# A change to a kernel

A Trainium2 kernel in raw Bass. Each change is traced through the code before it is run; then its result is given, and at the end why.

## The inputs

From the reference program:

~~~python
D_MODEL = 1024
BATCH = 1
SEQ = 512
DEPTH = 2
MIX_WIDTH = 2 * D_MODEL
HEAD_DIM = 64
BLOCK = 128
SWA_HEADS = (MIX_WIDTH // 4) // HEAD_DIM
SWA_KV_HEADS = SWA_HEADS // 4
SWA_WINDOW = 128
FOX_HEADS = (MIX_WIDTH // 4) // HEAD_DIM
SSM_HEAD_DIM = 64
SSM_HEADS = (MIX_WIDTH // 2) // SSM_HEAD_DIM
SSM_GROUPS = 2
SSM_STATE = 128
SSM_CONV = 4
SSM_CHUNK = 128
MEM_TOKENS = 256
MEM_HEADS = 4
MEM_HEAD_DIM = D_MODEL // MEM_HEADS
ROPE_THETA = 10000.0
EPS = 1e-6
NEG_INF = -1e30
SWA_W = SWA_HEADS * HEAD_DIM
SWA_KV_W = SWA_KV_HEADS * HEAD_DIM
FOX_W = FOX_HEADS * HEAD_DIM
SSM_W = SSM_HEADS * SSM_HEAD_DIM
SSM_BC_W = SSM_GROUPS * SSM_STATE
SSM_CONV_W = SSM_W + 2 * SSM_BC_W
IN_SPLITS = (SWA_W, SWA_KV_W, SWA_KV_W, SWA_W,
             FOX_W, FOX_W, FOX_W, FOX_HEADS, FOX_W,
             SSM_W, SSM_CONV_W, SSM_HEADS)
IN_W = SWA_W + 2 * SWA_KV_W + SWA_W + 4 * FOX_W + FOX_HEADS + SSM_W + SSM_CONV_W + SSM_HEADS
GRID_W = 64
CTX_LEN = 256
NA_HEADS = 6
def setup_inputs(seed=0):
    out = dict(first_inputs(seed))
    for name, value in second_inputs(seed + 1).items():
        if name != "x":
            out[name + "_2"] = value
    return out
def setup_inputs(seed=0):
    import zlib
    import numpy as np
    out = dict(_drawn_inputs(seed))
    spreads = {}
    factors = {'swa_sinks': 8.0,
     'ssm_norm_w': 2.934,
     'norm_xq_w': 8.0,
     'norm_mem_w': 8.0,
     'ctx_2': 2.879,
     'na_q_norm_2': 8.0,
     'na_k_norm_2': 8.0,
     'na_rpb_2': 6.704,
     'hg_norm_2': 2.961}
    for name, (base, spread) in spreads.items():
        noise = np.random.default_rng([zlib.crc32(name.encode()), seed]).standard_normal(out[name].shape)
        drawn = base * np.exp(spread * noise) if base else spread * noise
        out[name] = jnp.asarray(drawn.astype(out[name].dtype))
    for name, factor in factors.items():
        out[name] = (out[name] * factor).astype(out[name].dtype)
    return out
~~~

## The kernel

This version passes the check below. Parts that the changes do not touch are left out, as marked.

~~~python
import concourse.bass as bass
from concourse import mybir
from contextlib import ExitStack
import numpy as np
P = 128
D_MODEL, SEQ, DEPTH, MEM, CTX = 1024, 512, 2, 256, 256
KT = D_MODEL // P
ALL = SEQ + CTX
HD = 64
EPS = 1e-6
NEG = -1e30
GRID, NA_COLS, RPB_ROWS = 64, 16, 15
# ... lines 13 to 16 left out
C_IDENT, C_ONES, C_HEADS, C_ROT1, C_ROT2 = 0, 128, 256, 384, 512
# ... lines 18 to 24 left out
N_CONST = C_TOKEN + ALL // P
# ... lines 26 to 35 left out
def build(nc, names, out):
    f32 = mybir.dt.float32
    ALU, ACT, AX = mybir.AluOpType, mybir.ActivationFunctionType, mybir.AxisListType
    T = SEQ
    ctx = ExitStack()
    with ctx:
# ... lines 42 to 51 left out
        const = sb("const", N_CONST)
# ... lines 53 to 57 left out
        cond = sb("cond", 256)
# ... lines 59 to 67 left out
        banks = [ctx.enter_context(nc.psum_tensor(f"bank{i}", [P, 512], f32)) for i in range(6)]
# ... lines 69 to 77 left out
        def sem(name):
            return ctx.enter_context(nc.semaphore(name))
# ... lines 80 to 100 left out
        forget_in = [sem(f"forget_in{n}") for n in range(2)]
        swa_done = sem("swa_done")
        zeros_stored = sem("zeros_stored")
        rows_scaled = sem("rows_scaled")
        rows_added = sem("rows_added")
# ... lines 106 to 111 stand in the diff
        differences_ready = sem("differences_ready")
        key_exp_ready = sem("key_exp_ready")
        level_exp = sem("level_exp")
        scaled_by_pool = sem("scaled_by_pool")
        top_full = sem("top_full")
# ... lines 117 to 124 left out
        full_for_act, full_for_dve = sem("full_for_act"), sem("full_for_dve")
# ... lines 126 to 132 left out
        operand_ready = sem("operand_ready")
# ... lines 134 to 136 left out
        act_input = sem("act_input")
        act_output = sem("act_output")
# ... lines 139 to 176 left out
        class Engine:
            def __init__(self, eng, step):
                self.eng, self.step, self.done, self.awaited = eng, step, {}, {}
            def nth(self, s):
                self.awaited[s.name] = self.awaited.get(s.name, 0) + 1
                return self.awaited[s.name]
# ... lines 183 to 185 left out
            def link(self, ins, s=None, wait=True):
                s = s or self.step
                self.done[s.name] = self.done.get(s.name, 0) + 1
                ins.then_inc(s, 1)
                if wait:
                    self.eng.wait_ge(s, self.done[s.name])
# ... lines 192 to 274 left out
        def _(sp):
# ... lines 276 to 278 left out
            sp.dma_start(const[:, 0:C_LEVEL], names["consts"][:, 0:C_LEVEL]).then_inc(first_consts_in, 16)
# ... lines 280 to 283 left out
            for blk, l, phase in ORDER:
# ... lines 285 to 288 left out
                for n in range(UNITS[phase]):
                    if phase == "na" and n == 6:
# ... lines 291 to 293 left out
                        sp.dma_start(work[:, RPB_AT:RPB_AT + RPB_WIDTH], names["bias"][l]).then_inc(table_in, 16)
                    if unit == RING:
                        sp.dma_start(const[:, C_LEVEL:N_CONST], names["consts"][:, C_LEVEL:N_CONST]).then_inc(rest_in, 16)
# ... lines 297 to 310 left out
                sp.wait_ge(result_ready, f + 1)
                sp.dma_start(out[f * P:(f + 1) * P, :], x[:, f, 0:T]).then_inc(out_done, 16)
            sp.wait_ge(out_done, 16 * KT)
        def par1(l, at, n=1, rows=slice(0, P)):
            return par[rows, l * N_PAR1 + at:l * N_PAR1 + at + n]
# ... lines 316 to 322 stand in the diff
        prev = h_sb[:, 0:3072].rearrange("p (c n) -> p c n", c=3)
        xs_dec = h_sb[:, 3072:4096].rearrange("p (r n) -> p r n", r=2)
        e_off = h_sb[:, 4096:5120].rearrange("p (r n) -> p r n", r=2)
        diff = h_sb[:, 5120:6144].rearrange("p (r n) -> p r n", r=2)
        m_dec = [prob[:, n * T:(n + 1) * T] for n in range(3)] + [levels_sb[:, 0:T]]
        c_off = [probT[:, n * T:(n + 1) * T] for n in range(3)] + [levels_sb[:, T:2 * T]]
        cbm = cpad[:, 0:1024].rearrange("p (g n) -> p g n", g=2)
        gates = flat(11264, T)
        quarter_sums = flat(12288, ALL)
        acs = flat(11776, T)
        gtmp = flat(12288, T)
        tok = small[:, 0:192]
        w_st, chunk_decay = small[:, 192:256], small[:, 256:320]
        a_neg = small[FD, 320:321]
# ... lines 337 to 346 left out
        SPANS = (slice(0, T), slice(T, ALL))
# ... lines 348 to 490 left out
        def pe_second(pe, me, claim, freed, all_read, mm, weights, project, project_tokens, quarter_squares, add_quarters, attention, unit):
            def project2(b, src, reader="act", fresh=False, parts=range(2)):
# ... lines 493 to 495 left out
                for s in parts:
# ... lines 497 to 502 left out
                    ins.then_inc(full_for_act if reader == "act" else full_for_dve, 1)
            def tokens2(b, src, grid=None):
# ... lines 505 to 507 left out
                for j in range(6):
# ... lines 509 to 514 left out
                    if j in (3, 5):
                        ins.then_inc(full_for_act, 1)
# ... lines 517 to 523 left out
            def tile_ready():
                pe.wait_ge(operand_ready, me.nth(operand_ready))
            def hgrn(l):
                hn = head_norm_at(l)
                def head_sums():
                    pe.wait_ge(squares_ready, me.nth(squares_ready))
                    for s in parts_of(l):
                        claim(6 + s, "act")
                        mm(banks[6 + s][:, 0:(T, CTX)[s]], cst(C_HEADS), hn[:, SPANS[s]], True,
                           True).then_inc(full_for_act, 1)
                def turn_keys(i):
                    pe.wait_ge(key_exp_ready, 6 * l + i + 1)
                    for s in range(2):
# ... lines 537 to 542 left out
                        ins.then_inc(full_for_act, 1)
# ... lines 544 to 576 left out
                def outputs(i, ci, made):
# ... lines 578 to 599 left out
                    if d == 1 and ci == N_CH - 1:
                        ins.then_inc(full_for_act, 1)
# ... lines 602 to 636 left out
            def out2(l, head_sums):
# ... lines 638 to 650 left out
                pe.wait_ge(operand_ready, me.nth(operand_ready))
# ... lines 652 to 664 left out
            def experts(both):
                n_tok = 6 if both else 4
                w = weights()
                for s in range(1 + both):
# ... lines 669 to 675 left out
                    ins.then_inc(full_for_act, 1)
                parts_read = freed["act"]
                def turn_tokens(groups):
                    for n in groups:
# ... lines 680 to 684 left out
                        ins.then_inc(full_for_act, 1)
# ... lines 686 to 692 left out
                pe.wait_ge(operand_ready, me.nth(operand_ready))
# ... lines 694 to 701 left out
                pe.wait_ge(operand_ready, me.nth(operand_ready))
# ... lines 703 to 709 left out
                def slot_tokens():
                    pe.wait_ge(one_hot_ready, me.nth(one_hot_ready))
# ... lines 712 to 718 left out
                def turn_rows():
                    at["rows"] = at.get("rows", 0) + 1
                    for n in range(2 * (2 + both)):
# ... lines 722 to 728 left out
                        ins.then_inc(full_for_act, 1)
                    return freed["act"]
                def transpose_one_hots(q):
                    for n in [*(n for n, _ in spread_of(both, q)), *[2] * both]:
# ... lines 733 to 736 left out
                        ins.then_inc(full_for_act, 1)
# ... lines 738 to 747 left out
                def expert_pass(what, operand, rounds, reader, between=None):
                    base = first_bank[what]
                    groups = slot_groups(both)
                    for r in range(rounds):
                        w = []
                        for g, (bank, wide, members) in enumerate(groups):
# ... lines 754 to 766 left out
                            if r == rounds - 1:
                                ins.then_inc(full_for_act if reader == "act" else full_for_dve, 1)
# ... lines 769 to 781 left out
                def transpose_hidden():
                    for n, (m, _, _) in enumerate(slot_groups(both)):
                        pe.wait_ge(operand_ready, me.nth(operand_ready))
# ... lines 785 to 788 left out
                        ins.then_inc(full_for_act, 1)
# ... lines 790 to 845 left out
            def second_layer(l):
                norms()
                def head_sum(n):
                    pe.wait_ge(squares_ready, me.nth(squares_ready))
                    for s in head_parts(l, n):
                        claim(4 + s, "act")
                        mm(banks[4 + s][:, 0:(T, CTX)[s]], cst(C_HEADS), head_sq[n][:, SPANS[s]], True,
                           True).then_inc(full_for_act, 1)
                def rotation(n):
                    pe.wait_ge(head_ready, me.nth(head_ready))
# ... lines 856 to 886 left out
                pe.wait_ge(operand_ready, me.nth(operand_ready))
# ... lines 888 to 901 left out
        def act_second(act, me, A, bank_full, evacuate, squares, quarters, deviations, logs, attention):
            def await_input():
                act.wait_ge(act_input, me.nth(act_input))
            def norms(l, shift, both=True, fresh=True):
# ... lines 906 to 917 left out
                for s in range(1 + both):
                    for k in range(KT):
# ... lines 920 to 924 left out
                        else:
                            me.link(A(o, o, ACT.Identity, bias=modc(l, shift, k, s)), operand_ready, wait=False)
# ... lines 927 to 957 left out
            def key_exponentials(i):
# ... lines 959 to 961 left out
                for c in range(N_CH):
                    cs = slice(c * P, (c + 1) * P)
# ... lines 964 to 980 left out
            def hgrn(l):
# ... lines 982 to 998 left out
                def top_out(i, ci):
# ... lines 1000 to 1005 left out
                    for n, (_, m, early, late) in enumerate(blocks):
                        rows, cols = slice(early, early + m), slice(late, late + m)
# ... lines 1008 to 1035 left out
            def experts(both):
# ... lines 1037 to 1048 left out
                def gathered_out(q):
                    for n in range(6 if both else 4):
                        bank_full()
                        g = slice(4 * (n % 2), 4 * (n % 2) + 4)
                        bank = banks[6 + n % 2][:, :]
# ... lines 1054 to 1077 left out
                def down_out(q, half):
                    cols = slice(half * 512, half * 512 + 512)
# ... lines 1080 to 1097 left out
            def second_layer(l):
                logs()
                norms(l, 0, True, l == 0)
                def head_deviations(n):
                    w = slice(0, width(l) if n < 3 else ALL)
                    for s in head_parts(l, n):
                        bank_full()
                        me.link(A(head_sq[n][:, SPANS[s]], banks[4 + s][:, 0:(T, CTX)[s]], ACT.Ln, scale=1.0 / HD,
                                  bias=EPS), freed_by_act, wait=SPANS[s].stop == w.stop)
                    me.link(A(head_sq[n][:, w], head_sq[n][:, w], ACT.Exp, scale=-0.5), root_ready, wait=False)
                for n in range(9):
# ... lines 1109 to 1119 left out
                    if n < 4:
                        for k in (2 * n, 2 * n + 1):
                            me.link(A(by_rows(h_columns[:, k, :]), by_column(h[:, k, 0:T]), ACT.Copy),
                                    operand_ready if k == KT - 1 else None, wait=False)
# ... lines 1124 to 1156 left out
        def dve_second(dve, me, V, bank_full, await_, norm, attention):
            at = {}
            def modulated(which, both=True):
                for s in range(1 + both):
                    await_(root_ready)
                    for k in range(KT):
                        c = (which * KT + k) * 2 + s
                        me.link(V.scalar_tensor_tensor(out=h[:, k, SPANS[s]], in0=x[:, k, SPANS[s]],
                                                       scalar=mod_a[:, c:c + 1], in1=rstd[:, SPANS[s]], op0=ALU.mult,
                                                       op1=ALU.mult), act_input, wait=k == KT - 1)
# ... lines 1167 to 1176 left out
            def conv(l):
                z, at = conv_in, (1, T + 3)
                me.link(V.memset(z, 0.0))
                for n in range(6):
                    for s in parts_of(l):
                        bank = banks[7][:, 0:(T, CTX)[s]]
                        zz = z[:, at[s]:at[s] + (T, CTX)[s]]
                        await_(conv_full)
# ... lines 1185 to 1200 left out
            def head_norms(l):
                def head_norm(n):
                    await_(root_ready)
# ... lines 1204 to 1211 left out
                for n in range(6):
                    for s in head_parts(l, n):
# ... lines 1214 to 1216 left out
                        bank = banks[6 + s][:, 0:(T, CTX)[s]]
# ... lines 1218 to 1231 left out
            def gates(l):
# ... lines 1233 to 1237 left out
                await_(act_output)
# ... lines 1239 to 1246 left out
                for d in range(2):
                    if d:
                        await_(act_output)
# ... lines 1250 to 1254 left out
                    me.link(V.tensor_tensor(z, b[:, :, :], z, ALU.subtract), wait=False)
                    for n in range(3):
                        me.link(V.tensor_scalar(hg_tmp[(3 * d + n) % 4], b[:, n, :], lb[:, 3 * d + n:3 * d + n + 1], None,
                                                ALU.subtract), act_input, wait=False)
                    for n in range(3):
                        t = b[:, n, :]
                        await_(act_output)
# ... lines 1262 to 1270 left out
            def hgrn(l):
# ... lines 1272 to 1274 left out
                def level(i, n):
                    await_(act_output)
                    me.link(late_queries(V, l, i, n), scaled_ready if n == 6 else None, wait=False)
                def queries(i):
                    await_(act_output)
                    v = q_exp(l, i)[:, w]
                    me.link(V.tensor_tensor(v, v, hg_q[:, PASSES[i][0], w], ALU.mult), wait=False)
                def normed(p):
                    await_(root_ready)
# ... lines 1284 to 1288 left out
                for n in range(7):
                    me.link(level_difference(V, l, 0, n), act_input, wait=False)
# ... lines 1291 to 1293 left out
                for i, (p, d) in enumerate(PASSES):
                    if i < 2:
                        await_(sums_zeroed)
# ... lines 1297 to 1332 left out
            def choose(both):
# ... lines 1334 to 1341 left out
                await_(act_output)
# ... lines 1343 to 1382 left out
            def experts(l, both):
# ... lines 1384 to 1387 left out
                await_(one_hot_read)
# ... lines 1389 to 1399 left out
                for q in range(N_QUADS):
# ... lines 1401 to 1404 left out
                    for m, _, _ in slot_groups(both):
                        await_(act_output)
# ... lines 1407 to 1413 left out
                    if q + 1 < N_QUADS:
                        await_(one_hot_read)
# ... lines 1416 to 1454 left out
        def _(pool):
# ... lines 1456 to 1462 left out
            pool.wait_ge(zeros_stored, 16 * CHUNKS)
# ... lines 1464 to 1527 left out
        def _(pe):
# ... lines 1529 to 1533 left out
            full_sem = {"act": full_for_act, "dve": full_for_dve}
# ... lines 1535 to 1545 left out
            def mm(o, a, b, first, last):
                return nc.tensor.matmul(o, a, b, start=first, stop=last, skip_group_check=True)
            def weights(kt=KT):
                n = unit[0]
                unit[0] += 1
                slot, use, _ = places[n]
                pe.wait_ge(w_loaded[slot], 16 * use)
                return room(slot).rearrange("p (k n) -> p k n", k=kt)
            def project(b, rhs, n, reader="act", some=(0,), pieces=1, freer=None, fresh=False):
                if 0 in some:
                    claim(b, freer or reader)
                for piece in some:
                    w = weights()
                    for k in range(KT):
                        if fresh:
                            pe.wait_ge(operand_ready, me.nth(operand_ready))
# ... lines 1562 to 1576 left out
            def quarter_squares(b, tile, n):
                claim(b, "act")
                for k in range(KT):
                    if k % 2 == 0:
                        pe.wait_ge(squares_ready, me.nth(squares_ready))
                    at = slice(32 * (k % 4), 32 * (k % 4) + 32)
                    ins = mm(banks[b][at, 0:n], cst(C_ONES, 32), tile(k), k < 4, k >= 4)
                ins.then_inc(full_for_act, 1)
            def add_quarters(b, n, at=0):
                pe.wait_ge(quarters_ready, me.nth(quarters_ready))
                claim(b, None)
                mm(banks[b][:, 0:n], cst(C_ONES), quarter_sums[:, at:at + n], True, True).then_inc(full_for_act, 1)
            def in_pieces(n_units, per, rhs, lhs=None, token_major=()):
                for n in range(n_units):
# ... lines 1591 to 1593 left out
                    for piece in range(per):
# ... lines 1595 to 1606 left out
                        if piece == per - 1:
                            ins.then_inc(full_for_act, 1)
                            claim(b, "act")
                        yield
            def attention(units, scores_in, turned, beside=None, out_banks=(6, 7)):
# ... lines 1612 to 1614 left out
                for i in range(len(us) + 2):
# ... lines 1616 to 1632 left out
                    if 1 <= i <= len(us):
                        u = us[i - 1]
                        nb = u["nk"] // P
                        for c in range(0, 2 * nb, 4):
# ... lines 1637 to 1640 left out
                            for j in range(m):
                                s, kb = (c + j) // nb, (c + j) % nb
                                if kb == 0:
                                    pe.wait_ge(prob_ready, me.nth(prob_ready))
                                ins = nc.tensor.transpose(banks[b][:, j * P:(j + 1) * P],
                                                          scores_in(i - 1, s)[:, kb * P:(kb + 1) * P], ident)
                            ins.then_inc(full_for_act, 1)
# ... lines 1648 to 1671 left out
            def first_layer(l):
# ... lines 1673 to 1689 left out
                pe.wait_ge(operand_ready, me.nth(operand_ready))
                attention(swa_units(l), scores_in, turned, in_pieces(17, 2, hk, htok, range(9, 13)))
                all_read("act")
                pe.wait_ge(operand_ready, me.nth(operand_ready))
# ... lines 1694 to 1698 left out
                for c in range(CHUNKS):
                    cs = slice(c * P, (c + 1) * P)
# ... lines 1701 to 1705 left out
                pe.wait_ge(operand_ready, me.nth(operand_ready))
                for c in range(CHUNKS):
                    for g in range(2):
                        b = (2 * c + g) % 4
                        claim(b, "dve")
                        for j in range(4):
                            ins = nc.tensor.transpose(banks[b][:, j * P:(j + 1) * P],
                                                      xbc[:, 4 * g + j, c * P:(c + 1) * P], ident)
                        ins.then_inc(full_for_dve, 1)
                for g in range(2):
                    claim(g, "act")
                    for c in range(CHUNKS):
                        ins = nc.tensor.transpose(banks[g][:, c * P:(c + 1) * P],
                                                  xbc[:, 8 + g, c * P:(c + 1) * P], ident)
                    ins.then_inc(full_for_act, 1)
                for g in range(2):
                    b = (0, 3)[g]
                    claim(b, "dve")
                    for c in range(CHUNKS):
                        cs = slice(c * P, (c + 1) * P)
                        ins = mm(banks[b][:, cs], xbc[:, 8 + g, cs], xbc[:, 10 + g, cs], True, True)
                    ins.then_inc(full_for_dve, 1)
                all_read("act")
                for c in range(CHUNKS - 1):
                    for g in range(2):
                        pe.wait_ge(operand_ready, me.nth(operand_ready))
                        claim(1 + g, "dve")
                        mm(banks[1 + g][:, :], b_tok[:, g * CHUNKS + c, :], xs_dec[:, (2 * c + g) % 2, :],
                           True, True).then_inc(full_for_dve, 1)
# ... lines 1735 to 1756 stand in the diff
                def add_mod_rows(q):
                    for _ in range(4):
                        pe.wait_ge(mod_rows_ready, me.nth(mod_rows_ready))
                    for j in range(4):
# ... lines 1761 to 1776 stand in the diff
                        for earlier in range(1 + (c > 0)):
                            for hh in (2 * t, 2 * t + 1):
                                rows = slice(hh % 2 * 64, hh % 2 * 64 + 64)
                                cs, hs = slice(c * P, (c + 1) * P), slice(hh * 64, hh * 64 + 64)
                                if earlier:
                                    ins = mm(banks[b][rows, cs], prev[:, c - 1, hs], c_off[hh % 4][:, cs], False, True)
                                else:
                                    ins = mm(banks[b][rows, cs], xs_tok[:, c, hs], m_dec[hh % 4][:, cs], True, c == 0)
# ... lines 1785 to 1794 left out
                pe.wait_ge(mod_rows_ready, me.nth(mod_rows_ready))
# ... lines 1796 to 1817 left out
                pe.wait_ge(operand_ready, me.nth(operand_ready))
# ... lines 1819 to 1825 left out
        def _(act):
            me = Engine(act, act_step)
            A = nc.scalar.activation
            def bank_full():
                act.wait_ge(full_for_act, me.nth(full_for_act))
# ... lines 1831 to 1835 left out
            def squares(dst, src, n=KT, fresh=False, loading=False):
                for k in range(0, n, 2):
                    if loading:
                        act.wait_ge(x_in[k // 2], 16)
                    if fresh:
                        act.wait_ge(act_input, me.nth(act_input))
# ... lines 1842 to 1846 left out
            def deviations(b, o, copies):
                bank_full()
                me.link(A(o, banks[b][:, 0:o.shape[-1]], ACT.Ln, scale=1.0 / (D_MODEL * copies), bias=EPS))
                me.link(A(o, o, ACT.Exp, scale=-0.5), root_ready, wait=False)
            def attention(units, scores_in, turned, project_out=None, n_beside=0, per=1):
                us = list(units)
                turn = 0
                for i in range(len(us) + 1):
                    if i < len(us):
                        u = us[i]
                        for s, sub in enumerate(u["subs"]):
                            act.wait_ge(max_ready, me.nth(max_ready))
# ... lines 1859 to 1877 left out
            def fox_inputs(l, n):
                bank = banks[2 + n % 2]
                if n == 0:
# ... lines 1881 to 1885 left out
                    me.link(A(gtmp[0:72, :], gtmp[0:72, :], ACT.Ln, bias=1.0), act_output, wait=False)
# ... lines 1887 to 1895 left out
            def first_layer(l):
# ... lines 1897 to 1913 left out
                if l == 0:
                    act.wait_ge(zeros_stored, 16 * CHUNKS)
                attention(fox_units(l), scores_in, turned,
                          lambda n: evacuate(y[:, 8 + n, :], banks[2 + n % 2][:, :], ACT.Silu), 8, 2)
                def convolved(n):
                    act.wait_ge(act_input, me.nth(act_input))
                    me.link(A(xbc[:, n, :], prob[:, n % 2 * ALL:n % 2 * ALL + T], ACT.Silu,
                              bias=par1(l, A_CONVB + n)), act_output, wait=False)
                for n in range(12):
                    bank_full()
                    if n == 0:
                        act.wait_ge(act_input, me.nth(act_input))
# ... lines 1926 to 1931 left out
                    evacuate(b_tok[:, g * 4:g * 4 + 4, :], banks[g][:, :].rearrange("p (c n) -> p c n", c=4))
                act.wait_ge(act_input, me.nth(act_input))
                me.link(A(small[:, 192:320], small[:, 192:320], ACT.Exp), act_output, wait=False)
                def mod_rows_out(t):
                    for g in mod_groups_of(t):
                        bank_full()
# ... lines 1938 to 1949 stand in the diff
                me.notify(mod_rows_ready)
                act.wait_ge(act_input, me.nth(act_input))
                logs()
                squares(h[:, :, 0:T], y[:, 8:16, :])
# ... lines 1954 to 1962 left out
                for n in range(8):
                    if n == 1:
                        deviations(5, rstd[:, 0:T], 32)
                    evacuate(tiles(6144, 2, D_MODEL)[:, :, n * P:(n + 1) * P],
                             banks[n % 4][:, 0:MEM].rearrange("p (j n) -> p j n", j=2))
                for n in range(8):
                    evacuate(flat(n * T, T), banks[n % 4][:, :], scale=(D_MODEL // 4) ** -0.5)
# ... lines 1970 to 1972 left out
            act_second(act, me, A, bank_full, evacuate, squares, quarters, deviations, logs, attention)
        @block.vector
        def _(dve):
            me = Engine(dve, dve_step)
            V = nc.vector
            def bank_full():
                dve.wait_ge(full_for_dve, me.nth(full_for_dve))
            def await_(s):
                dve.wait_ge(s, me.nth(s))
            def norm(dst, src, weight, r, ready=operand_ready):
                await_(root_ready)
                for k in range(KT):
                    me.link(V.scalar_tensor_tensor(out=dst[:, k, :], in0=src[:, k, :], scalar=weight(k),
                                                   in1=rstd[:, r], op0=ALU.mult, op1=ALU.mult),
                            ready if ready is operand_ready or k % 2 else None, wait=k == KT - 1)
            def attention(units, scores_in, between=None, beside=None, beside_at=(), out_banks=(6, 7)):
# ... lines 1989 to 1991 left out
                for i in range(len(us) + 2):
# ... lines 1993 to 1995 left out
                    if i < len(us):
# ... lines 1997 to 2026 left out
                        await_(exp_ready)
                        await_(exp_ready)
# ... lines 2029 to 2035 left out
                    if i >= 2 and us[i - 2]["closes"]:
                        u = us[i - 2]
                        bank_full()
                        for n in range(u["slots"]):
                            bank = banks[out_banks[(out_n + n) % len(out_banks)]]
# ... lines 2041 to 2052 left out
            def first_layer(l):
# ... lines 2054 to 2063 left out
                me.notify(operand_ready)
# ... lines 2065 to 2068 left out
                def decays():
                    await_(act_output)
                    rows = slice(0, 8)
                    me.link(V.scalar_tensor_tensor(out=gates[rows, :], in0=gates[rows, :], scalar=0.0, in1=gtmp[rows, :],
                                                   op0=ALU.min, op1=ALU.subtract))
# ... lines 2074 to 2077 left out
                    me.link(V.scalar_tensor_tensor(out=gates[FD, :], in0=gates[FD, :], scalar=0.0, in1=gtmp[FD, :],
                                                   op0=ALU.max, op1=ALU.add))
                    me.link(V.tensor_scalar(a_neg, a_neg, -1.0, None, ALU.mult))
                    me.link(V.tensor_scalar(gtmp[FD, :], gates[FD, :], a_neg, None, ALU.mult))
                    yield
                    for n in range(CHUNKS):
                        cs = slice(n * P, (n + 1) * P)
                        me.link(V.tensor_tensor_scan(acs[FD, cs], gtmp[FD, cs], gtmp[FD, cs], 0.0, ALU.add, ALU.bypass))
# ... lines 2086 to 2091 stand in the diff
                me.notify(act_input)
                for n in range(12):
                    await_(raw_ready)
                    if n >= 2:
                        await_(act_output)
# ... lines 2097 to 2099 left out
                    for j in range(1, 4):
                        me.link(V.scalar_tensor_tensor(out=acc, in0=cpad[:, at + j:at + j + T],
                                                       scalar=par1(l, A_CONV + 4 * n + j), in1=acc,
                                                       op0=ALU.mult, op1=ALU.add), wait=j < 3,
                                s=act_input if j == 3 else None)
                await_(act_output)
                await_(act_output)
                me.notify(operand_ready)
# ... lines 2108 to 2113 stand in the diff
                    return s.rearrange("p (e a) -> p e a", a=1).to_broadcast([P, 8, HD])
                def by_head(v):
                    return v.rearrange("p (e d) -> p e d", e=8)
                for c in range(CHUNKS):
                    for g in range(2):
                        bank_full()
                        me.link(V.tensor_tensor(by_head(xs_tok[:, c, g * T:(g + 1) * T]), by_head(banks[(2 * c + g) % 4][:, :]),
                                                per_head(tok, c, g), ALU.mult), freed_by_dve, wait=False)
                lower = cst(C_LOWER).rearrange("p (a n) -> p a n", a=1).to_broadcast([P, 4, P])
                for g in range(2):
                    bank_full()
                    me.link(V.tensor_tensor(cbm[:, g, :].rearrange("p (c n) -> p c n", c=4),
                                            banks[(0, 3)[g]][:, :].rearrange("p (c n) -> p c n", c=4), lower,
                                            ALU.mult), freed_by_dve)
                await_(act_output)
                dve.wait_ge(freed_by_dve, me.done["freed_by_dve"])
                def decayed(n):
                    c, g = n // 2, n % 2
                    me.link(V.tensor_tensor(by_head(xs_dec[:, n % 2, :]), by_head(xs_tok[:, c, g * T:(g + 1) * T]),
                                            per_head(w_st, c, g), ALU.mult), operand_ready, wait=False)
                decayed(0)
                decayed(1)
                for n in range(6):
                    c, g = n // 2, n % 2
                    bank_full()
# ... lines 2139 to 2144 left out
                        me.link(V.tensor_tensor(s, s, banks[1 + g][:, :], ALU.add), freed_by_dve)
                    if n + 2 < 6:
                        decayed(n + 2)
                def pair_out(t):
                    bank_full()
                    me.link(V.scalar_tensor_tensor(out=gtmp, in0=xbc[:, t, :], scalar=par1(l, A_SKIP + t),
                                                   in1=banks[4 + t % 2][:, :], op0=ALU.mult, op1=ALU.add), freed_by_dve)
                    me.link(V.tensor_tensor(y[:, 8 + t, :], y[:, 8 + t, :], gtmp, ALU.mult))
# ... lines 2153 to 2167 stand in the diff
                me.notify(act_input)
                norm(y[:, 8:16, :], y[:, 8:16, :], lambda k: par1(l, A_SSM + k), slice(0, T))
                bank_full()
                by_unit = banks[4][:, :].rearrange("p (n j r) -> p j n r", n=4, j=4)
                for q in range(3):
                    me.link(V.tensor_tensor(modv[l][:, 32 * q:32 * q + 32].rearrange("p (j n s) -> p j n s", j=4, n=4),
                                            by_unit[:, :, :, 2 * q:2 * q + 2],
                                            par2(l, B_MOD + 16 * q, 16).rearrange("p (j n s) -> p j n s", j=4, n=4).to_broadcast(
                                                [P, 4, 4, 2]), ALU.add), freed_by_dve if q == 2 else None)
                def added(n):
                    bank_full()
                    me.link(V.tensor_tensor(x[:, n, 0:T], x[:, n, 0:T], banks[n % 4][:, :], ALU.add), freed_by_dve)
                    if n % 2:
                        me.notify(act_input)
# ... lines 2182 to 2189 left out
                me.notify(operand_ready)
# ... lines 2191 to 2199 left out
            dve_second(dve, me, V, bank_full, await_, norm, attention)
        stack.close()
def constants():
# ... lines 2203 to 2208 left out
    half = HD // 2
# ... lines 2210 to 2244 left out
def second_tables():
    f = np.float32
    half, quarter = HD // 2, HD // 4
# ... lines 2248 to 2259 left out
def parameters(a):
    out = np.zeros((P, DEPTH * (N_PAR1 + N_PAR2)), np.float32)
    for l in range(DEPTH):
# ... lines 2263 to 2267 left out
        p[:, A_CONV:A_CONV + 48] = a["conv_w"][l].reshape(4, 12, P).transpose(2, 1, 0).reshape(P, 48)
# ... lines 2269 to 2282 left out
        p[:, B_KN] = np.tile(a["na_k_norm_2"][l], 2)
        p[:, B_HGN] = np.tile(a["hg_norm_2"][l], 2)
        p[:, B_LB:B_LB + 12] = a["hg_lb_logits_2"].reshape(12, P).T
        p[:, B_CONV:B_CONV + 6] = a["conv_w_2"][l].reshape(3, 2, P).transpose(2, 1, 0).reshape(P, 6)
# ... lines 2287 to 2292 stand in the diff
def first_stream(a, l):
    w = a["w_in"][l]
    at = np.cumsum([0, 512, 128, 128, 512, 512, 512, 512, 8, 512, 1024, 1536, 16])
    q_a, k_a, v_a, g_a, q_b, k_b, v_b, f_b, g_b, z, xbc, dt = (w[:, at[i]:at[i + 1]] for i in range(12))
    def paired(m):
        return m.reshape(-1, 2, 4, HD).transpose(0, 2, 1, 3).reshape(-1, 512)
    narrow = np.zeros((D_MODEL, P), w.dtype)
    narrow[:, 0:8] = f_b
    narrow[:, 32:48] = dt
    narrow[:, 64:72] = f_b
    wo = a["w_out"][l].copy()
# ... lines 2304 to 2310 stand in the diff
    q, k, v, hq, hf, hb, hi, hgate, b, c, u = (w[:, at[i]:at[i + 1]] for i in range(11))
    out = [units_of(np.concatenate([q, k, v, *(m[:, t * P:(t + 1) * P] for t in range(2) for m in (c, u, b)), hf, hb, hq, hi, hgate], axis=1)),
           units_of(a["w_out_2"][l])]
# ... lines 2314 to 2321 stand in the diff
        of = [shape(a[name][l, 4 * q + e]) for e in range(4)]
        return [of[e][r:r + 1] for r in range(4) for e in range(4)]
    n_quads = N_EXPERTS // 4
    out += quad("w_exp_gate_2", 0, in_rows)
    for q in range(n_quads):
        out += quad("w_exp_up_2", q, in_rows)
        if q + 1 < n_quads:
            out += quad("w_exp_gate_2", q + 1, in_rows)
        out += quad("w_exp_down_2", q, in_columns)
    return out
def bias_windows(rpb):
    rows = np.arange(SEQ // GRID)
    heads = []
    for hh in range(NA_HEADS):
# ... lines 2336 to 2346 left out
    return np.concatenate(heads, axis=1).astype(np.float32)
# ... lines 2348 to 2375 left out
~~~

## The check

Each version is built for the chip and then run in the instruction-level simulator with its race detector on. The run must end, and the outputs must be finite and agree with the reference within bounds. A version can fail by a data race, a semaphore race, a deadlock, NaN or inf, wrong values, a read of memory that it has not written, or a refusal by the build. The simulator fills memory that was never written with NaN and refuses most reads of bytes that still belong to an earlier tile. The race detector takes semaphore waits and drains, with what follows from them, as order. Queue order serves between TensorE's matmuls and transposes, except in the row-tile case below; on another engine it does not order a compute instruction's write after an earlier compute instruction's read, whatever the distance. It also counts as data races, when nothing orders them, two engines on one PSUM bank and 32-partition quadrant, reads included; two matmuls from different row tiles of one tiling mode into one bank and quadrant; and two Pool instructions in which different Q7 cores both read or both write the same 16 partitions, the cores being counted from each operand's start partition. A wait on an engine's compute instruction covers its earlier compute instructions. Most reads of SBUF or PSUM bytes last written under another tensor's name are refused, padding included.

## Change 1, to the kernel above

~~~diff
--- before.py
+++ after.py
@@ -106,6 +106,7 @@
         sums_in = sem("sums_in")
         quarters_ready = sem("quarters_ready")
         one_hot_read = sem("one_hot_read")
+        spread_read = sem("spread_read")
         scaled_ready = sem("scaled_ready")
         gates_ready = sem("gates_ready")
         inputs_read = sem("inputs_read")
@@ -316,7 +317,7 @@
         def par2(l, at, n=1, rows=slice(0, P)):
             base = DEPTH * N_PAR1 + l * N_PAR2
             return par[rows, base + at:base + at + n]
-        FD, CHUNKS, HEADS = slice(32, 48), SEQ // P, 16
+        FD, FD2, CHUNKS, HEADS = slice(32, 48), slice(96, 112), SEQ // P, 16
         SUM_BANKS = (0, 1, 6)
         xbc = tiles(0, 12, T)
         xs_tok, b_tok = tiles(6144, CHUNKS, D_MODEL), tiles(10240, 8, P)
@@ -1735,22 +1736,22 @@
                 def broadcast_sums(hh):
                     if hh >= HEADS:
                         return
-                    b = SUM_BANKS[hh % 3]
+                    b, rows = SUM_BANKS[hh % 3], (FD, FD2)[hh % 2]
                     claim(b, None)
-                    one = const[FD, C_IDENT + 32 + hh:C_IDENT + 33 + hh]
-                    mm(banks[b][:, :], one.to_broadcast([16, P]), acs[FD, :], True, True).then_inc(full_for_act, 1)
+                    one = const[rows, C_IDENT + rows.start + hh:C_IDENT + rows.start + hh + 1]
+                    mm(banks[b][:, :], one.to_broadcast([16, P]), acs[rows, :], True, True).then_inc(full_for_act, 1)
                 def mod_unit(n):
                     if n % 16 == 3 and n > 16:
                         add_mod_rows(n // 16 - 1)
                     b = 2 + n // 4 % 2
                     if n % 4 == 0:
                         claim(b, "act")
-                    w = weights()
-                    for k in range(KT):
+                    w = weights(2)
+                    for j in range(2):
+                        k = n % 4 * 2 + j
                         g = slice(32 * (k % 4), 32 * (k % 4) + 32)
-                        ins = mm(banks[b][g, n % 4 * P:(n % 4 + 1) * P], cond[:, 32 * k:32 * k + 32], w[:, k, :],
-                                 k < 4, k >= 4)
-                        if k == 0:
+                        ins = mm(banks[b][g, :], cond[:, 32 * k:32 * k + 32], w[:, j, :], k < 4, k >= 4)
+                        if j == 0:
                             ins.then_inc(w_turn, 1)
                     if n % 4 == 3:
                         ins.then_inc(full_for_act, 1)
@@ -1761,16 +1762,17 @@
                         ins = mm(banks[7][32 * j:32 * j + 32, :], cst(C_PICK + 4 - 2 * q, 32), mod_rows[j], q == 0, q == 2)
                     if q == 2:
                         ins.then_inc(full_for_act, 1)
-                for hh in range(3):
+                for hh in range(2):
                     broadcast_sums(hh)
                 pe.wait_ge(cond_ready, me.nth(cond_ready))
                 claim(7, "act")
                 for t in range(HEADS // 2):
                     for n in range(PER_PAIR):
                         mod_unit(PER_PAIR * t + n)
+                    pe.wait_ge(operand_ready, me.nth(operand_ready))
                     for half in range(2):
-                        pe.wait_ge(operand_ready, me.nth(operand_ready))
-                        broadcast_sums(2 * t + half + 3)
+                        broadcast_sums(2 * t + 2 + half)
+                    pe.wait_ge(operand_ready, me.nth(operand_ready))
                     b = 4 + t % 2
                     claim(b, "dve")
                     for c in range(CHUNKS):
@@ -1938,12 +1940,19 @@
                         me.link(A(mod_rows[g % 4], banks[2 + g % 2][:, :], ACT.Copy), freed_by_act)
                         me.notify(mod_rows_ready)
                 for hh in range(HEADS):
+                    r, bank = hh % 2, banks[SUM_BANKS[hh % 3]]
+                    if hh >= 2 and r == 0:
+                        mod_rows_out(hh // 2 - 1)
                     bank_full()
-                    me.link(A(e_off[:, hh % 2, :], banks[SUM_BANKS[hh % 3]][:, :], ACT.Exp), act_output, wait=False)
-                    if hh >= 2 and hh % 2 == 0:
-                        mod_rows_out(hh // 2 - 1)
-                    act.wait_ge(act_input, me.nth(act_input))
-                    me.link(A(diff[:, hh % 2, :], diff[:, hh % 2, :], ACT.Exp), act_output, wait=False)
+                    if hh >= 2:
+                        act.wait_ge(spread_read, HEADS * l + hh - 1)
+                    me.link(A(e_off[:, r, P:T], bank[:, P:T], ACT.Exp), act_output, wait=False)
+                    if hh >= 2:
+                        act.wait_ge(spread_read, HEADS * l + hh)
+                    for c in range(CHUNKS):
+                        cs = slice(c * P, (c + 1) * P)
+                        me.link(A(diff[:, r, cs], bank[:, cs], ACT.Exp, bias=tok[:, 64 + c * 16 + hh:65 + c * 16 + hh]),
+                                act_output if c == CHUNKS - 1 else None, wait=False)
                 mod_rows_out(HEADS // 2 - 1)
                 bank_full()
                 me.link(A(mod_sums, banks[7][:, :], ACT.Copy), freed_by_act)
@@ -2086,6 +2095,7 @@
                 attention(swa_units(l), scores_in, decays())
                 me.notify(operand_ready)
                 me.notify(swa_done)
+                me.link(V.tensor_copy(acs[FD2, :], acs[FD, :]), wait=False)
                 attention(fox_units(l), scores_in)
                 for r in range(2):
                     me.link(V.memset(cpad[:, r * (T + 4):r * (T + 4) + 3], 0.0))
@@ -2108,6 +2118,7 @@
                 bank_full()
                 me.link(V.tensor_copy(tok, banks[4][:, 0:192]), freed_by_dve)
                 me.link(V.tensor_tensor(w_st, tok[:, 128:192], tok[:, 64:128], ALU.subtract))
+                me.link(V.tensor_scalar(tok[:, 64:128], tok[:, 64:128], -1.0, None, ALU.mult), wait=False)
                 me.link(V.tensor_copy(chunk_decay, tok[:, 128:192]), act_input, wait=False)
                 def per_head(v, c, g):
                     s = v[:, c * 16 + g * 8:c * 16 + g * 8 + 8]
@@ -2153,15 +2164,11 @@
                 for hh in range(HEADS):
                     r, g = hh % 2, hh // 8
                     await_(act_output)
-                    for c in range(CHUNKS):
-                        cs = slice(c * P, (c + 1) * P)
-                        me.link(V.tensor_scalar(diff[:, r, cs], banks[SUM_BANKS[hh % 3]][:, cs],
-                                                tok[:, 64 + c * 16 + hh:65 + c * 16 + hh],
-                                                0.0, ALU.subtract, ALU.min), act_input if c == 3 else None, wait=False)
+                    me.link(V.tensor_tensor(c_off[hh % 4][:, P:T], xbc[:, 10 + g, P:T], e_off[:, r, P:T], ALU.mult),
+                            spread_read, wait=False)
                     await_(act_output)
-                    me.link(V.tensor_tensor(m_dec[hh % 4], diff[:, r, :], cbm[:, g, :], ALU.mult), wait=False)
-                    me.link(V.tensor_tensor(c_off[hh % 4], xbc[:, 10 + g, :], e_off[:, r, :], ALU.mult),
-                            operand_ready)
+                    me.link(V.scalar_tensor_tensor(out=m_dec[hh % 4], in0=diff[:, r, :], scalar=1.0, in1=cbm[:, g, :],
+                                                   op0=ALU.min, op1=ALU.mult), operand_ready)
                     if hh >= 3 and r:
                         pair_out((hh - 3) // 2)
                 pair_out(7)
@@ -2287,6 +2294,8 @@
         p[:, B_COND:B_COND + 16:2] = columns(a["c_2"][0])
         p[:, B_COND + 1:B_COND + 16:2] = columns(a["c_ctx_2"])
     return out
+def in_rows(w):
+    return w.reshape(4, 2, P, 512).transpose(0, 2, 1, 3).reshape(4, P, 1024)
 def units_of(w):
     k, n = w.shape[0] // (KT * P), w.shape[1] // P
     return w.reshape(k, KT, P, n, P).transpose(3, 0, 2, 1, 4).reshape(n * k, P, KT * P)
@@ -2304,7 +2313,7 @@
     wo[0:512] = a["w_out"][l][0:512].reshape(2, 4, HD, -1).transpose(1, 0, 2, 3).reshape(512, -1)
     cols = np.concatenate([paired(q_a), k_a, v_a, paired(g_a), narrow, q_b, k_b, v_b, g_b, z, xbc], axis=1)
     out1 = units_of(wo)[[0, 2, 4, 6, 1, 3, 5, 7, 8, 9, 10, 11, 12, 13, 14, 15]]
-    return [units_of(cols), units_of(a["w_mod_2"][l]), out1] + [units_of(a[n][l]) for n in ("w_mk", "w_mv", "w_mq", "w_mo")]
+    return [units_of(cols), np.concatenate([in_rows(a["w_mod_2"][l][:, g:g + 512]) for g in range(0, 6 * D_MODEL, 512)]), out1] + [units_of(a[n][l]) for n in ("w_mk", "w_mv", "w_mq", "w_mo")]
 def second_stream(a, l):
     w = a["w_in_2"][l]
     at = np.cumsum([0] + [384] * 8 + [256] * 3)
@@ -2314,8 +2323,6 @@
     router = np.zeros((D_MODEL, P), w.dtype)
     router[:, 0:N_EXPERTS] = a["w_router_2"][l]
     out.append(units_of(router))
-    def in_rows(w):
-        return w.reshape(4, 2, P, 512).transpose(0, 2, 1, 3).reshape(4, P, 1024)
     def in_columns(w):
         return w.reshape(2, 2, P, 2, 512).transpose(3, 0, 2, 1, 4).reshape(4, P, 1024)
     def quad(name, q, shape):
~~~

### Trace

1. Hunks in order.
 a. New semaphore `spread_read`.
 b. `FD2 = slice(96, 112)`.
 c. `broadcast_sums` alternates rows `FD`/`FD2`. `mod_unit` takes `weights(2)` and writes 512 columns per matmul into bank 2 or 3.
 d. The pair loop primes two broadcasts instead of three, and both later broadcasts follow one `operand_ready` wait.
 e. ScalarE: `mod_rows_out` moves ahead of `bank_full`, `e_off` covers only `P:T`, and `diff` is made from the bank with `bias=tok[...]`.
 f. VectorE: copy of `acs[FD]` to `acs[FD2]`.
 g. VectorE: `tok[:, 64:128]` negated in place.
 h. VectorE head loop: `c_off` first (`spread_read`), then `m_dec` by min 1 and multiply (`operand_ready`).
 i. Host: `in_rows` becomes global and `w_mod_2` is packed with it.

2. Semaphore counts. ScalarE gives `act_output` twice per head (`e_off`, last `diff` chunk) and VectorE awaits it twice. The 16 `act_input` increments of the old `diff` are gone, and so are the 16 waits on ScalarE. `operand_ready` is given once per head, and the tensor queue waits twice per t, 16 in all. `spread_read` gains 16 per layer, matching the base `HEADS * l`. The counts balance.

3. Does the order on `full_for_act` still match? The tensor queue gives: sums 0, 1; groups of t=0; sums 2, 3; groups of t=1; sums 4, 5; and so on to sums 14, 15 and then the groups of t=7. ScalarE takes: head 0, head 1, `mod_rows_out(0)`, head 2, head 3, `mod_rows_out(1)`, head 4, ending in `mod_rows_out(7)`. The orders are the same, which is why the call moved before `bank_full`.

4. Can the reordered loop lock up? For t=0 the first `operand_ready` needs `m_dec(0)`, hence sums 0, already issued; the second needs sums 1, also issued. For t=5 (taking six units per pair, 48 over 8), n=35 calls `add_mod_rows(1)`, needing group 7, which ended at n=31 in the same t. ScalarE drains it in `mod_rows_out(5)` at head 12, after heads up to 11. Sums 10 and 11 were issued at t=4. Head 11's wait is for `c_off(10)`, behind `pair_out(3)` at head 9, and pair 3 was multiplied at t=3. ScalarE therefore reaches group 7. Last trip t=7: sums 16 and 17 return at `hh >= HEADS`. No cycle shows.

5. Banks of the sums. After the first wait at t, `m_dec(2t)` has finished. Sums 2t+2 go to the bank of head 2t-1, whose `m_dec` was awaited in the previous trip. Sums 2t+3 go to the bank of head 2t; its `diff` reads precede `m_dec(2t)`. At t=0: sums 2 in bank 6, sums 3 in bank 0 after head 0. Consecutive users of one bank come from different row tiles (32 and 96). The race rule cares, but the `operand_ready` wait stands between them through ScalarE's read, so they are ordered. VectorE no longer reads these banks.

6. `e_off` and `diff` slots. Head hh rewrites `e_off[:, r]` after `spread_read >= 16l + hh - 1`, which is `c_off(hh-2)` complete. It rewrites `diff[:, r]` after `16l + hh`, meaning `c_off(hh-1)` complete; that op issues after `m_dec(hh-2)`, whose `link` has its default wait. Head 2: values 1 and 2, covering `c_off(0)` and `m_dec(0)`. Head 15: 14 and 15. Heads 0 and 1 have no such wait; `bank_full` for sums 0 covers earlier tensor reads of `h_sb`, the region that holds both. Ordered.

7. `c_off` and `m_dec` reuse. Slot hh%4 is rewritten at head hh; the readers are matmuls of head hh-4. `pair_out(0)` at head 3 waits for pair 0 before head 4 writes slot 0, and `pair_out(1)` at head 5 precedes head 6. `c_off` columns 0:P are no longer written; the reader runs `range(1 + (c > 0))`, so `prev` times `c_off` starts at c=1. No unwritten read. `operand_ready` sits on `m_dec`, later on the same engine than `c_off`, so it covers both.

8. `tok`. The negation follows `w_st`, which read the old values and was waited for. The next op, `chunk_decay`, raises `act_input`, and ScalarE waits for that before its exponential of `small[:, 192:320]`; so the bias reads are ordered. `per_head(tok, ...)` uses columns 0:64 only. The bias is a `[128, 1]` operand, which the Trainium skill's "ScalarE: Activation LUTs" page allows. Sign: exp(sum_t − sum_s), as before.

9. `acs[FD2]`. The copy reads `acs[FD]`, each scan of which was waited for; the input starts at partition 32 and the output at 96, both quadrant starts, with a single input. The tensor queue reads it long after later VectorE signals. Identity column 96+hh over rows 96:112 picks row 96+hh, so the one-hot is right, and stationary and moving operands share start 96. Whether an unseen line writes rows 96:112 of that region during fox attention is not printed; the visible forget rows stop at 72.

10. `mod_unit`. `in_rows` sends (1024, 512) to 4 units of [P, 2·512]; unit u, half j holds rows (2u+j)·128, and k = n%4·2 + j agrees. There are 12 column groups of 4 units, 48 in all, as before. Quadrant k%4 gets start at k<4 (units 0, 1) and adds at k≥4 (units 2, 3); each start clears only its own quadrant's bits. An output of 512 fp32 fills one bank. `w_turn` still rises once per unit. `second_stream` finds `in_rows` as a global.

11. Values of `diff`. The minimum was before the exponential and is now after. For t<s inside a diagonal block the exponent is positive and can pass 88, giving inf. Then min(inf, 1)=1, and `cbm` is masked to 0 there, so the product is 0 and no NaN arises. For t≥s the exponent is at most 0 and min 1 changes nothing beyond rounding. Would an inf in `diff` itself be refused? The stated check demands finite outputs; the size of the decays is not printed, so this stays a possible failure, not a shown one.

12. Weighing. No race, cycle or wrong index was found. The riskiest new access is ScalarE's `diff` write, closed by `act.wait_ge(spread_read, HEADS * l + hh)` with the default wait of `m_dec`. The residual doubt is an intermediate inf from the unclamped exponential, neutralised by `op0=ALU.min`. The forecast is a pass, with E as the most likely alternative.

Verdict before the run: it passes the check (chance of passing: 69 in 100).

### Result

The version produced NaN or inf.

~~~text
NonfiniteError: dt.float32@bank1_set+128:[[512, 128], [1, 128]]_acted has 167 nonfinite elements, 1.019287109375%
~~~

## Trying a fix

Step 11 found it: the `bank1_set+128` activation is the chunk 1 Exp of a head with `hh % 3 == 1`; 167 of 16384 results (1.019 %) are nonfinite. The repair must bound the exponent before Exp, still on ScalarE, so that VectorE stays off the sum banks.

~~~diff
--- before.py
+++ after.py
@@ -1952,6 +1952,7 @@
                     for c in range(CHUNKS):
                         cs = slice(c * P, (c + 1) * P)
-                        me.link(A(diff[:, r, cs], bank[:, cs], ACT.Exp, bias=tok[:, 64 + c * 16 + hh:65 + c * 16 + hh]),
-                                act_output if c == CHUNKS - 1 else None, wait=False)
+                        me.link(A(diff[:, r, cs], bank[:, cs], ACT.Relu, scale=-1.0,
+                                  bias=tok[:, 64 + c * 16 + hh:65 + c * 16 + hh]), wait=c == CHUNKS - 1)
+                    me.link(A(diff[:, r, :], diff[:, r, :], ACT.Exp, scale=-1.0), act_output, wait=False)
                 mod_rows_out(HEADS // 2 - 1)
                 bank_full()
@@ -2119,5 +2120,4 @@
                 me.link(V.tensor_copy(tok, banks[4][:, 0:192]), freed_by_dve)
                 me.link(V.tensor_tensor(w_st, tok[:, 128:192], tok[:, 64:128], ALU.subtract))
-                me.link(V.tensor_scalar(tok[:, 64:128], tok[:, 64:128], -1.0, None, ALU.mult), wait=False)
                 me.link(V.tensor_copy(chunk_decay, tok[:, 128:192]), act_input, wait=False)
                 def per_head(v, c, g):
~~~

Relu of tok minus sum is never negative, so Exp with `scale=-1.0` stays in 0 to 1 and equals the old clamped value; tok must then stay positive, hence the dropped negation. The wait on the last Relu covers all four before Exp reads `diff`, and `act_output` still rises twice per head. A fault hidden so far, such as an unseen writer of rows 96:112, or a race after this point, is the main remaining risk. Chance of passing: 82 in 100.

The patched version passed the check.

The pass confirms that bounding the exponent before Exp removes the overflow; it was not run on a chip. The patch cures the fault and keeps exponentials and bank reads on ScalarE. It gives up the one-pass `diff` and the negation: per head, four Relus replace the four Exps, and one Exp over the whole of `diff[:, r, :]` and one wait are added; `op0=ALU.min` is now redundant. "tok must then stay positive" is false: `tok` must stay un-negated, and its running sums fall.

## Why change 1 failed

The check decides: it lists "NaN or inf" as a failure without limiting it to outputs, and it refused a ScalarE result before VectorE's minimum. In the passing kernel `0.0, ALU.subtract, ALU.min` bounded the exponent before Exp, over masked positions too. By the code, the later minimum turns inf into 1 and the masked `cbm` zeroes it, so a chip would likely give right values (not run).

The trace in hindsight. Step 11 went wrong. It derived the exact event, "the exponent is positive and can pass 88, giving inf", and then left it as "a possible failure, not a shown one". It took the rule to be that "The stated check demands finite outputs". Step 12 accordingly called the inf "neutralised by `op0=ALU.min`", which comes one engine too late for the check.

The size of the decays was treated as open. The removed clamp was the clue: without it the exponent can sum up to 127 steps of a 128-token chunk, so an average step of about 0.7 is enough to overflow.

The counts, bank rotation and semaphore thresholds in steps 2 to 6 hold on recount, and step 10's packing agrees with the code. The patched version keeps all of them and passes.

To carry over. When a change moves a clamp from before an exponential to after it, bound the exponent over masked positions as well: this check refuses an inf in an intermediate result even if a later minimum and mask would remove it.
